# A change to a kernel

A Trainium2 kernel in Tile. Each change is traced through the code before it is run; then its result is given, and at the end why.

## The inputs

From the reference program:

~~~python
D_MODEL = 1024
BATCH = 1
SEQ = 256
DEPTH = 2
CONV_W = D_MODEL // 4
CONV_WIDTH = 31
DIFF_HEADS = 4
DIFF_HD = D_MODEL // 16
DIFF_VD = 2 * DIFF_HD
DN_HEADS = 4
DN_HD = D_MODEL // 16
DN_CONV = 5
DN_CHUNK = 64
Q_BLOCK = 128
ROPE_THETA = 10000.0
MIX_WIDTH = CONV_W + DIFF_HEADS * DIFF_VD + DN_HEADS * DN_HD
D_FF = 11 * D_MODEL // 4
N_EXPERTS = 8
TOP_K = 2
D_FF_EXPERT = 7 * D_MODEL // 2
N_DENSE = (DEPTH + 1) // 2
N_MOE = DEPTH // 2
DEEPNORM_ALPHA = (2 * DEPTH) ** 0.25
DEEPNORM_BETA = (8 * DEPTH) ** -0.25
LN_EPS = 1e-5
PROJ_SIZES = (2 * CONV_W,
              DIFF_HEADS * 2 * DIFF_HD,
              DIFF_HEADS * 2 * DIFF_HD,
              DIFF_HEADS * DIFF_VD,
              3 * DN_HEADS * DN_HD,
              DN_HEADS * DN_HD,
              2 * DN_HEADS,
              2 * DN_HEADS)
PROJ_DIM = sum(PROJ_SIZES)
DEPTH_2 = 1
GRID_W = 64
N_HEADS = 8
N_KV_HEADS = 2
HEAD_DIM = 64
GQA_GROUP = N_HEADS // N_KV_HEADS
LRU_BLOCKS = 8
LRU_C = 8.0
def setup_inputs(seed=0):
    out = dict(first_inputs(seed))
    for name, value in second_inputs(seed + 1).items():
        if name != "x":
            out[name + "_2"] = value
    return out
def setup_inputs(seed=0):
    import zlib
    import numpy as np
    out = dict(_drawn_inputs(seed))
    spreads = {}
    factors = {'conv_dw_b': 2.954,
     'conv_ln_g': 5.244,
     'conv_ln_b': 4.141,
     'diff_subln_g': 4.656,
     'dn_norm_g': 8.0,
     'norm1_g_2': 3.325,
     'q_norm_g_2': 25.804,
     'k_norm_g_2': 29.026,
     'ba_f_2': 64.0,
     'bx_f_2': 33.913,
     'ba_b_2': 64.0,
     'bx_b_2': 46.804,
     'norm2_g_2': 14.404,
     'up_conv_b_2': 29.499,
     'final_g_2': 7.941,
     'lru_conv_b_2': 7.78}
    for name, (base, spread) in spreads.items():
        noise = np.random.default_rng([zlib.crc32(name.encode()), seed]).standard_normal(out[name].shape)
        drawn = base * np.exp(spread * noise) if base else spread * noise
        out[name] = __import__('jax').numpy.asarray(drawn.astype(out[name].dtype))
    for name, factor in factors.items():
        out[name] = (out[name] * factor).astype(out[name].dtype)
    return out
~~~

## The kernel

This version passes the check below. Parts that the changes do not touch are left out, as marked.

~~~python
import math
from contextlib import ExitStack, nullcontext
import numpy as np
import concourse.bass as bass
import concourse.tile as tile
from concourse import mybir
from concourse._compat import with_exitstack
F32 = mybir.dt.float32
F32R = mybir.dt.float32r
I32 = mybir.dt.int32
AF = mybir.ActivationFunctionType
OP = mybir.AluOpType
AX = mybir.AxisListType
PSUM = bass.MemoryType.PSUM
S = 256
D = 1024
P = 128
# ... lines 18 to 28 left out
WIDE = 192
MORE = 3
KT = D // P
ALPHA = 4.0 ** 0.25
LN_EPS = 1e-5
UNIT = 4 * 272
CONST_COLS = {}
def constants():
# ... lines 37 to 39 left out
    same = half[:, None] == half[None, :]
    m = np.arange(64)
    out = []
    def put(name, a):
# ... lines 44 to 84 left out
class K:
    def __init__(self, tc, ctx, a):
        self.tc, self.ctx, self.a = tc, ctx, a
        self.nc = tc.nc
        self.V, self.A, self.G, self.T = self.nc.vector, self.nc.scalar, self.nc.gpsimd, self.nc.tensor
        self.const = self.pool("const", 1)
        self.wp = self.pool("wp", 1)
        self.xp = self.pool("xp", 1)
        self.ps = ctx.enter_context(tc.tile_pool(name="ps", bufs=1, space=PSUM))
        self.n = 0
        self.chunk = 0
        self.raws = [(self.wp, 3)]
# ... lines 97 to 104 left out
    def pool(self, name, bufs):
        return self.ctx.enter_context(self.tc.tile_pool(name=name, bufs=bufs))
# ... lines 107 to 111 left out
    def c(self, name, pat=None, **kw):
        o, n = CONST_COLS[name]
        a, b, t = [x for x in self.cst if x[0] <= o < x[1]][-1]
        ap = t[:, o - a:o - a + n]
        return ap.rearrange(pat, **kw) if pat else ap
    def bank(self, tag="mm", bufs=None):
        self.n += 1
        bufs = bufs or 4
        return self.ps.tile([P, 512], F32, tag=tag, name=f"{tag}{self.n}", bufs=bufs)
    def load(self, ap, n=4096):
        src = self.raws[self.chunk % len(self.raws)]
        self.chunk += 1
        raw = src[0].tile([P, 4096], F32, tag="raw", name=f"raw{self.chunk}", bufs=src[1]) if isinstance(src, tuple) else src
        self.nc.sync.dma_start(raw[:, :n], ap)
        return raw
    def split(self, src, shape, H=None, L=None, eng=None):
        self.n += 1
        hold = None
        if H is None:
            a, b = shape
            if self.hold:
                eng, hold = self.hold.pop(0)
            H = self.wp.tile([P, UNIT], F32R, tag="wH", name=f"wH{self.n}", bufs=4)[:, :a * b].rearrange(
                "p (a b) -> p a b", a=a)
            L = self.wp.tile([P, UNIT], F32R, tag="wL", name=f"wL{self.n}", bufs=4)[:, :a * b].rearrange(
                "p (a b) -> p a b", a=a)
        self.A.copy(H, src)
        with self.tc.issue_after(hold.ins) if hold else nullcontext():
            (eng or self.V).tensor_tensor(L, src, H.bitcast(F32), OP.subtract)
        return H, L
    def mm3(self, out, lh, ll, rh, rl, start, stop):
        self.T.matmul(out, lhsT=lh, rhs=rh, start=start, stop=False)
        self.T.matmul(out, lhsT=lh, rhs=rl, start=False, stop=False)
        return self.T.matmul(out, lhsT=ll, rhs=rh, start=False, stop=stop)
    def transpose(self, out, in_):
        n = in_.shape[0]
        self.tlast = self.T.transpose(out, in_, self.c("ident")[:n, :n])
    def rsqrt(self, out, src, scale, eps):
        self.V.tensor_scalar(out, src, scale, eps, op0=OP.mult, op1=OP.add)
        n = out.shape[1]
        return self.G.tensor_tensor(out, out, self.half_neg.to_broadcast([P, n]), OP.pow)
    def to_T(self, xn, HT, LT, width=D, t=None, tag="mm"):
# ... lines 154 to 157 left out
        else:
            for k in range(0, width // P, m):
# ... lines 160 to 165 left out
                last = self.V.tensor_tensor(LT[o], v, HT[o].bitcast(F32), OP.subtract)
# ... lines 167 to 170 left out
    def load_x(self, xT, xH, xL):
        for i in range(2):
            ks = slice(i * 4, i * 4 + 4)
# ... lines 174 to 180 left out
    def copy(self, name, out, in_):
        e = self.step(name)
        (e.copy if e is self.A else e.tensor_copy)(out, in_)
    def scale(self, name, out, in_, by):
        e = self.step(name)
        e.mul(out, in_, by) if e is self.A else e.tensor_scalar(out, in_, by, None, op0=OP.mult)
    def proj_T2(self, b, src, xH, xL, pat=None):
        for j in range(2):
            H, L = self.split(src[:, :, j * P:j * P + P], (KT, P), eng=self.unit_eng(pat))
            for k in range(KT):
                last = self.mm3(b[:, j * 256:j * 256 + 256], H[:, k], L[:, k], xH[:, k, :], xL[:, k, :], k == 0,
                                k == KT - 1)
        return last
    def proj_nat(self, outs, src, m, xH, xL, k0=0, first=0, last=KT - 1, pat=None):
        n, N = src.shape[1:]
        for j0 in range(0, n, m):
            H, L = self.split(src[:, j0:j0 + m], (m, N), eng=self.unit_eng(pat))
# ... lines 198 to 202 left out
    def layer_norm(self, r, t, g, b, add=None):
        V = self.V
# ... lines 205 to 227 left out
    def rms(self, xn, t, g, dst, add=None):
# ... lines 229 to 241 left out
    def warm(self, n, after=None):
        b = self.bank()
        z = self.zero[:, None, :].to_broadcast([P, 4, P])
        with self.tc.issue_after(after.ins) if after else nullcontext():
            for i in range(n):
                last = self.T.matmul(b.rearrange("p (a b) -> p a b", a=4), lhsT=self.zero, rhs=z, start=i == 0, stop=i == n - 1)
        return last
    def finish(self, xn, p, mm, HT, LT, after=None):
# ... lines 250 to 259 left out
        V = self.V
        ax, ex, z2 = (self.sm(list(x.shape), tag + c, 1) for c in "abc")
        V.scalar_tensor_tensor(ax, x, -1.0, x, op0=OP.mult, op1=OP.max)
        self.A.activation(ex, ax, AF.Exp, scale=-1.0)
        V.tensor_scalar(ax, ex, 2.0, None, op0=OP.add)
# ... lines 265 to 270 left out
        V.scalar_tensor_tensor(out, out, 1.0, ex, op0=OP.add, op1=OP.mult)
        V.tensor_scalar(ax, x, 0.0, None, op0=OP.max)
        V.scalar_tensor_tensor(out, out, 2.0, ax, op0=OP.mult, op1=OP.add)
    def sm(self, shape, tag, bufs=4):
        self.n += 1
        return self.mp.tile(shape, F32, tag="sm_" + tag, name=f"sm_{tag}{self.n}", bufs=bufs)
    def wk(self, cols, tag, bufs):
        self.n += 1
        return self.mp.tile([P, cols], F32, tag=tag, name=f"{tag}{self.n}", bufs=bufs)
    def mixer(self, layer, xn, xH, xL, after):
        V, A, G, T, a = self.V, self.A, self.G, self.T, self.a
# ... lines 282 to 284 left out
        def part(o, cols):
            r = self.load(w_in[P * o:P * (o + KT * cols)].rearrange("(p n) -> p n", p=P), KT * cols)
            return r[:, 0:KT * cols].rearrange("p (k f) -> p k f", k=KT)
# ... lines 288 to 324 left out
        held = None
# ... lines 326 to 335 left out
        acc = [[self.bank("acc") for n in range(2)] for t in range(2)]
# ... lines 337 to 342 left out
        after = after()
# ... lines 344 to 358 left out
    def gates(self, rows, shared):
        V, A, G, T = self.V, self.A, self.G, self.T
# ... lines 361 to 376 left out
        V.tensor_scalar(beta, beth, 1.0, 0.5, op0=OP.add, op1=OP.mult)
        V.tensor_scalar(beth, beta, 0.5, None, op0=OP.mult)
# ... lines 379 to 381 left out
        shared.update(beta=beta, beth=beth, g=g, mb=mb, E=E)
# ... lines 383 to 406 left out
    def deltanet(self, kz, qv, pp, rows, yH, yL, shared):
        V, A, G, T = self.V, self.A, self.G, self.T
# ... lines 409 to 447 left out
        def chunks(w, dst, m):
            bs = [self.bank("acc"), self.bank("acc")]
            for e in range(2):
                r = slice(e * 64, e * 64 + 64)
                for t in range(2):
                    for hp in range(2):
                        for h2 in range(2):
                            cs = slice(t * P + h2 * 64, t * P + h2 * 64 + 64)
                            o = (t * 2 + hp) * 64
                            T.matmul(bs[e][h2 * 64:h2 * 64 + 64, o:o + 64], lhsT=kT[r, hp, cs], rhs=w[r, hp, cs],
                                     start=True, stop=True)
            for e in range(2):
                ev = lambda ap: ap.rearrange("p (d r e m) -> p d r e m", d=2, e=2, m=64)[:, :, :, e]
                kv = bs[e][:, None, 0:256].rearrange("p o (r m) -> p o r m", m=64).to_broadcast([P, 2, 4, 64])
                V.tensor_tensor(ev(dst), kv, ev(m), OP.mult)
# ... lines 463 to 547 left out
        for r in range(8):
            for q in range(4):
                up = q % 2 == 0
                s = r if up else 8 + r
                src = qs[q + 1] if up else qs[q - 1]
# ... lines 553 to 592 left out
        V.tensor_scalar(eG8, eG, 0.125, None, op0=OP.mult)
# ... lines 594 to 618 left out
        for d in range(2):
# ... lines 620 to 623 left out
            for h2 in range(2):
                src = b[hv[h2]].rearrange("p (t n) -> p t n", t=2)
# ... lines 626 to 629 left out
        for h2 in range(2):
            hs = hv[h2]
# ... lines 632 to 644 left out
        for st in range(4):
# ... lines 646 to 659 left out
            if st < 3:
                Sn = self.wk(256, "S", 2).rearrange("p (d e n) -> p d e n", d=2, e=2)
                for d, (t, h2, hs) in enumerate(where):
                    if st:
                        V.tensor_tensor(Sn[:, d], St[:, d], dS[:, h2, d, t, :, None].to_broadcast([P, 2, 64]), OP.mult)
                    for h in range(4):
                        T.matmul(xb[h2][hv[h % 2], 128 + (h // 2) * 64:192 + (h // 2) * 64], lhsT=kd[hs, d * 8 + t * 4 + h],
                                 rhs=vnew[hs, h // 2, h % 2], start=True, stop=True)
# ... lines 668 to 672 left out
            for d, (t, h2, hs) in enumerate(where):
                for h in range(4):
                    e, c = h % 2, (t * 2 + h // 2) * 64
                    if st:
                        T.matmul(o[e][hs, c:c + 64], lhsT=qdT[hv[e], d, t, h // 2, hs], rhs=St[hv[e], d, h // 2],
                                 start=False, stop=st == 3 and e != h2 and h >= 2)
                    c += 256 * (e != h2)
                    T.matmul(o[h2][hs, c:c + 64], lhsT=QK[hs, d * 8 + t * 4 + h], rhs=vnew[hs, h // 2, e],
# ... lines 681 to 688 left out
        for h2 in range(2):
            self.copy("oc", o4[hv[h2], ::1 - 2 * h2], b4(h2, o[h2]))
# ... lines 691 to 705 left out
    def conv_branch(self, raw, xH, xL, pp, yH, yL, layer):
        V, A, G, T = self.V, self.A, self.G, self.T
        cb = []
        raw = raw()
        for u in range(2):
            b = self.bank()
            self.proj_T2(b, raw[:, :, u * 256:u * 256 + 256], xH, xL, pat=PATS[layer][4])
            cb.append(b.rearrange("p (j s) -> p j s", j=2))
# ... lines 714 to 721 left out
        A.activation(th, cb[1], AF.Tanh, scale=0.5)
# ... lines 723 to 725 left out
        acc = cv()
        yield
        prod = self.wk(1024, "t32", 1).rearrange("p (k s) -> p k s", k=4)
        for j in range(2):
            tw = w[:, j * 31:j * 31 + 31]
            A.activation(acc[:, j], cp[:, j, 15:271], AF.Identity, scale=tw[:, 15:16], bias=wb[:, j:j + 1])
# ... lines 732 to 735 left out
            else:
                for k0, n in ((0, 4), (4, 4), (8, 4), (12, 3), (16, 4), (20, 4), (24, 4), (28, 3)):
                    win = cp[:, j, k0:k0 + 256]
                    win = bass.AP(tensor=win.tensor, offset=win.offset, ap=[win.ap[0], [1, n], [1, 256]])
# ... lines 740 to 759 left out
        for t in range(2):
            ts = slice(t * P, (t + 1) * P)
# ... lines 762 to 765 left out
        for j in range(2):
            A.activation(th[:, j], acc[:, j], AF.Tanh, scale=hg[:, j:j + 1], bias=hg[:, 2 + j:3 + j])
            A.activation(u[:, j], acc[:, j], AF.Identity, scale=g[:, j:j + 1], bias=lb[:, j:j + 1])
        V.scalar_tensor_tensor(u, th, 1.0, u, op0=OP.add, op1=OP.mult)
# ... lines 770 to 773 left out
        self.split(v, None, yH[:, 0:2], yL[:, 0:2])
    def diff_attention(self, raws, xH, xL, rows, lambda_init, yH, yL, layer):
        V, A, G, T = self.V, self.A, self.G, self.T
# ... lines 777 to 782 left out
        V.reduce_sum(l2, pr, axis=AX.X)
# ... lines 784 to 787 left out
        for i in range(2):
            bs = [self.bank(), self.bank()]
            self.proj_nat(bs, raws(i), 2, xH, xL, pat=PATS[layer][1 + i])
            dst = self.wk(1024, "aT", 2).rearrange("p (h s) -> p h s", h=4)
            for t in range(2):
# ... lines 793 to 802 left out
                self.copy(f"rot{i}", dst[:, :, t * P:(t + 1) * P], b.rearrange("p (h s) -> p h s", h=4))
            qkT.append(dst)
# ... lines 805 to 807 left out
        self.proj_nat(bs, raws(2), 2, xH, xL, pat=PATS[layer][3])
        v = self.wk(1024, "av", 1).rearrange("p (t n) -> p t n", t=2)
        for t in range(2):
            self.copy("vv", v[:, t], bs[t])
        yield
        for t in range(2):
            for hp in range(2):
                if t + hp:
                    yield last
                hs = slice(2 * hp, 2 * hp + 2)
# ... lines 818 to 828 left out
                for h in range(2):
                    for m in range(2):
                        A.activation(pt[:, m, h], sh[m][:, h], AF.Exp, bias=mx[:, m, h:h + 1], scale=0.125,
# ... lines 832 to 841 left out
                self.copy("pT", pT, sh[0])
                for h in range(2):
                    for k in range(2):
                        last = T.matmul(ob[:, h * P:(h + 1) * P], lhsT=pT[:, h, k * P:(k + 1) * P],
# ... lines 846 to 852 left out
                for h in range(2):
                    ds = slice(h * P, (h + 1) * P)
                    V.scalar_tensor_tensor(yd[:, ds], ob[:, ds], rs[:, h:h + 1], gs, op0=OP.mult, op1=OP.mult)
                    self.transpose(sb[0][:, ds], yd[:, ds])
                o = (slice(None), slice(4 + 2 * hp, 6 + 2 * hp), slice(t * P, (t + 1) * P))
                self.split(sb[0][:, 0:256].rearrange("p (k s) -> p k s", k=2), None, yH[o], yL[o])
        yield last
    def ffn_wide(self, xH, xL, chunks, post, after):
        acc = [[self.bank("acc") for n in range(2)] for t in range(2)]
        total = sum(c[0] for c in chunks) // 2
        units, pend = [], []
        def down(items, after=None):
            HL = [(i, j, hH, hL, self.split(src[:, j:j + 1], (1, D))) for hH, hL, src, i in items for j in range(2)]
            for t in range(2):
                ts = slice(t * P, (t + 1) * P)
                for n in range(2):
                    for i, j, hH, hL, (H, L) in HL:
                        ns = slice(n * 512, n * 512 + 512)
                        mm = self.mm3(acc[t][n], hH[:, j, ts], hL[:, j, ts], H[:, 0, ns], L[:, 0, ns],
                                 i == 0 and j == 0, i == total - 1 and j == 1)
                if after:
                    after(t, acc[t], mm)
        f0 = 0
        for nf, pa, pb, pd in chunks:
            cols = nf * P
            ra, rb, rd = (self.load(p, KT * cols) for p in (pa, pb, pd))
            ra, rb = (r[:, :KT * cols].rearrange("p (k f) -> p k f", k=KT) for r in (ra, rb))
            rd = rd[:, :KT * cols].rearrange("p (f d) -> p f d", d=D)
            for u in range(nf // 2):
                banks = []
                for r in (ra, rb):
                    b = self.bank()
                    self.proj_T2(b, r[:, :, u * 256:u * 256 + 256], xH, xL)
                    banks.append(b)
                h = post(banks[0], banks[1], f0 + 2 * u)
                self.n += 1
                hH = self.mp.tile([P, 2, S], F32R, tag="hH", name=f"hH{self.n}", bufs=2)
                hL = self.mp.tile([P, 2, S], F32R, tag="hL", name=f"hL{self.n}", bufs=2)
                self.split(h, None, hH, hL)
                units.append((hH, hL, rd[:, 2 * u:2 * u + 2], len(units)))
                if 1 < len(units) < total:
                    down(units[-2:-1])
            f0 += nf
        down(units[-2:], after)
    def swiglu(self, ba, bb, f):
        s = self.wk(512, "ff", 3)
        self.A.activation(s, ba, AF.Silu)
        self.V.tensor_tensor(s, s, bb, OP.mult)
        return s.rearrange("p (j s) -> p j s", j=2)
    def logits(self, t, xH, xL):
# ... lines 903 to 905 left out
        ts = slice(t * P, (t + 1) * P)
        for k in range(KT):
            self.T.matmul(bv, lhsT=xH[:, k, ts], rhs=self.rr[:, k], start=k == 0, stop=False)
            last = self.T.matmul(bv, lhsT=xL[:, k, ts], rhs=self.rr[:, k], start=False, stop=k == KT - 1)
        if t == 1 and WARM[2]:
            self.warm(WARM[2], last)
    def route(self):
        V, A, G, T, a = self.V, self.A, self.G, self.T, self.a
# ... lines 914 to 920 left out
        self.consts(self.mp, CONST_COLS["split2"], CONSTS.shape[1])
# ... lines 922 to 928 left out
        A.copy(lg, bv[:, :, 0:8])
# ... lines 930 to 933 left out
        def pick(dst, src, mx):
            V.reduce_max(mx, src, axis=AX.X)
            V.tensor_tensor(eq, src, bc(mx), OP.is_equal)
# ... lines 937 to 940 left out
            V.scalar_tensor_tensor(dst, dst, 0.0, eq, op0=OP.is_equal, op1=OP.mult)
# ... lines 942 to 947 left out
        V.tensor_scalar(g1, e2, 1.0, None, op0=OP.add)
        V.reciprocal(g1, g1)
        V.tensor_tensor(e2, e2, g1, OP.mult)
        V.tensor_tensor(comb, sel1, bc(g1), OP.mult)
        V.tensor_tensor(l2, sel, bc(e2), OP.mult)
        V.tensor_tensor(comb, comb, l2, OP.add)
        V.tensor_tensor(sel, sel, sel1, OP.add)
        V.tensor_copy(zs[:, 1], sel[:, 0])
        V.tensor_tensor(zs[:, 2], sel[:, 0], sel[:, 1], OP.add)
        b = self.bank()
        T.matmul(b[:, 0:24], lhsT=self.c("before"), rhs=selz, start=True, stop=False)
        T.matmul(b[:, 0:24], lhsT=self.c("ones"), rhs=zs, start=False, stop=True)
        place = s8("place")
        V.scalar_tensor_tensor(place, b[:, 0:16].rearrange("p (t e) -> p t e", t=2), 1.0, sel, op0=OP.add, op1=OP.mult)
        V.tensor_scalar(place, place, -1.0, None, op0=OP.add)
        cnt = take([P, 8])
        V.tensor_copy(cnt, b[:, 16:24])
        c7 = cnt[:, 1:8]
        ahead, tie = take([P, 7, 7]), take([P, 7, 7])
        ca, cb = c7[:, None, :].to_broadcast([P, 7, 7]), c7[:, :, None].to_broadcast([P, 7, 7])
        V.tensor_tensor(ahead, ca, cb, OP.is_gt)
        V.tensor_tensor(tie, ca, cb, OP.is_equal)
        V.tensor_tensor(tie, tie, self.c("low8", "p (e f) -> p e f", e=8)[:, 0:7, 0:7], OP.mult)
        V.tensor_tensor(ahead, ahead, tie, OP.add)
        rank = take([P, 7])
        V.reduce_sum(rank, ahead, axis=AX.X)
        io = self.c("iota")
        R = ahead
        V.tensor_tensor(R, rank[:, None, :].to_broadcast([P, 7, 7]), io[:, 0:7, None].to_broadcast([P, 7, 7]), OP.is_equal)
        def by_rank(dst, src, n):
            for i in range(n):
                V.tensor_tensor(tie, R, src(i)[:, None, :].to_broadcast([P, 7, 7]), OP.mult)
                V.reduce_sum(dst(i), tie, axis=AX.X)
        ids, ns = take([P, 7]), take([P, 7])
        by_rank(lambda i: ids, lambda i: io[:, 1:8], 1)
        idi = self.xp.tile([P, 8], I32, name="idi")
        V.tensor_copy(idi[:, 0:7], ids)
        pl, cm = self.xp.tile([P, 2, 8], F32, name="pl"), s8("cm")
        V.tensor_copy(pl[:, :, 0:1], place[:, :, 0:1])
        V.tensor_copy(cm[:, :, 0:1], comb[:, :, 0:1])
        by_rank(lambda i: pl[:, i, 1:8], lambda i: place[:, i, 1:8], 2)
        by_rank(lambda i: cm[:, i, 1:8], lambda i: comb[:, i, 1:8], 2)
# ... lines 990 to 1037 stand in the diff
                self.transpose(b[:, t * P:(t + 1) * P], oh[:, t, sl].bitcast(F32))
            for t in range(2):
                T.matmul(b[:, 256:258], lhsT=oh[:, t, sl], rhs=cmp_[:, t, r], start=t == 0, stop=t == 1)
            o = self.mp.tile([P, S], F32R, tag="ohT", name=f"ohT{self.n}", bufs=2)
            V.tensor_copy(o, b[:, 0:S])
            ohT.append(o)
            gc = self.sm([P, 2], "gc")
            V.tensor_copy(gc, b[:, 256:258])
            V.tensor_tensor(gc[:, 0:1], gc[:, 0:1], gc[:, 1:2], OP.add)
            gcs.append(gc)
        yield
        for i, (gc, acc) in enumerate(zip(gcs, accs())):
            h = tile(D, "rscr" if i else "yH")
            h = [h[:, ns] for ns in half]
            l = [self.wk(512, "ff", 3).bitcast(F32R) for n in half] if i else [tile(D, "yL")]
            l = l if i else [l[0][:, ns] for ns in half]
            for n in range(2):
                A.activation(h[n], acc[n], AF.Copy, scale=gc[:, 0:1])
                V.scalar_tensor_tensor(l[n], acc[n], gc[:, 0:1], h[n].bitcast(F32), op0=OP.mult, op1=OP.subtract)
            ys.append((h, l))
        yield
        for t in range(2):
            for n in range(2):
                b = self.bank()
                for i in range(len(slots)):
                    for j, y in enumerate(ys[i]):
# ... lines 1064 to 1153 stand in the diff
        self.raws, self.chunk = [(self.wp, 3)] * 3 + [(self.mp, MORE)] * MORE, 0
        xnH = self.mp.tile([P, 2, D], F32R, tag="xnH", name="xnH")
        xnL = self.mp.tile([P, 2, D], F32R, tag="xnL", name="xnL")
        with self.tc.issue_after(self.last.ins):
# ... lines 1158 to 1184 stand in the diff
        mm = self.warm(WARM[3]) if WARM[3] else None
        for t in range(2):
            self.layer_norm(xn, t, g, b)
        for t in range(2):
            p, *_ = self.rms(xn, t, g2, h)
        xH, xL = self.xT_tiles("b2")
        self.finish(h, p, mm, xH, xL)
        return xH, xL, ahead
    def block2_loads(self, n0, n1):
        parts = {"l": [(0, 512)], "q": [(512, 512), (1024, 256)], "y": [(1280, 512)]}
        order = sorted(parts, key=ORDER2.index)
        raws = []
        for g in order:
            for o, n in parts[g]:
                if n0 <= len(raws) < n1:
                    r = self.load(self.a["w_in2"][P * KT * o:P * KT * (o + n)].rearrange("(p n) -> p n", p=P), KT * n)
                    raws.append((g, r[:, 0:KT * n].rearrange("p (k f) -> p k f", k=KT)))
                else:
                    raws.append((g, None))
        return [r for r in raws if r[1] is not None]
    def block2_in(self, xn, xH, xL, ahead):
        V, A, G, T, a = self.V, self.A, self.G, self.T, self.a
        lp = self.mp.tile([P, 44], F32, tag="lp", name="lp")
        A.dma_start(lp, a["lru_p"])
        gr = self.mp.tile([P, 128], F32, tag="gr", name="gr")
        A.dma_start(gr, a["qk_g"].partition_broadcast(P))
        self.consts(self.mp, CONST_COLS["split"], CONST_COLS["split2"])
        lw = self.mp.tile([P, 16, P], F32, tag="lw", name="lw")
        A.dma_start(lw, a["lru_w"])
        yH, yL = self.xT_tiles("b2y")
        left = self.block2_loads(3, 4)
        raws = lambda g: [r for n, r in ahead + left if n == g]
        gy = self.wk(1024, "gy", 1).rearrange("p (j s) -> p j s", j=4)
        gens = {
            "y": self.lru_gate(raws("y")[0], xH, xL, gy),
            "l": self.lru(raws("l")[0], xH, xL, yH, yL, lp, lw, gy),
            "q": self.gqa(*raws("q"), xH, xL, yH, yL, gr),
        }
        for g in ORDER2:
            next(gens[g], None)
        for g in gens:
            assert next(gens[g], 0) == 0, g
        acc = [[self.bank("acc") for n in range(2)] for t in range(2)]
        wos = [self.load(a["w_out2"][n])[:, :4096].rearrange("p (k f) -> p k f", k=KT) for n in range(2)]
# ... lines 1229 to 1231 left out
        HL = [(n, k, self.split(wos[n][:, k:k + 2], (2, 512))) for n in range(2) for k in (0, 2)]
        h = self.wk(2048, "h2", 1).rearrange("p (t d) -> p t d", t=2)
        g, rms = self.row(a["rows2"][1]), []
        for t in range(2):
            ts = slice(t * P, (t + 1) * P)
            for n, k, (H, L) in HL:
                for j in range(2):
                    mm = self.mm3(acc[t][n], yH[:, k + j, ts], yL[:, k + j, ts], H[:, j], L[:, j], False, k + j == 3)
            rms.append(self.rms(xn, t, g, h, lambda n, r: V.tensor_tensor(r, r, acc[t][n], OP.add)))
            p = next(rms[t])
        for r in rms:
            list(r)
        self.finish(h, p, mm, yH, yL)
        return h, yH, yL
    def block2(self, xn, xH, xL, ahead):
        V, A, G, T, a = self.V, self.A, self.G, self.T, self.a
        h, xH, xL = self.block2_in(xn, xH, xL, ahead)
        up = self.mp.tile([P, 48 * 4], F32, tag="upp", name="upp")
        A.dma_start(up, a["up_p"])
        cw = up[:, 0:144].rearrange("p (f k) -> p f k", k=3)
        def post(bg, bv, f):
            outs = []
            for b, f0 in ((bg, f), (bv, f + 24)):
                s = self.wk(1024, "l4", 8)[:, 0:512]
                for j in range(2):
                    d, sr, fj = s[:, j * 256:j * 256 + 256], b[:, j * 256:j * 256 + 256], f0 + j
                    A.activation(d, sr, AF.Identity, scale=cw[:, fj, 1:2], bias=up[:, 144 + fj:145 + fj])
                    V.scalar_tensor_tensor(d[:, 1:], sr[:, :-1], cw[:, fj, 0:1], d[:, 1:], op0=OP.mult, op1=OP.add)
                    V.scalar_tensor_tensor(d[:, :-1], sr[:, 1:], cw[:, fj, 2:3], d[:, :-1], op0=OP.mult, op1=OP.add)
                outs.append(s)
# ... lines 1262 to 1266 left out
        def after(t, acc, mm):
            rms.append(self.rms(xn, t, g, h, lambda n, r: V.tensor_tensor(r, r, acc[n], OP.add)))
            next(rms[t])
# ... lines 1270 to 1280 left out
    def lru(self, rx, xH, xL, yH, yL, lp, lw, gy):
        V, A, G, T, a = self.V, self.A, self.G, self.T, self.a
        cw, cb, gb, lam = lp[:, 0:16], lp[:, 16:20], lp[:, 20:36], lp[:, 36:44]
        t4 = lambda tag="l4", bufs=8: self.wk(1024, tag, bufs).rearrange("p (j s) -> p j s", j=4)
        xc = t4("xc", 1)
        for u in range(2):
            b = self.bank("acc")
            self.proj_T2(b, rx[:, :, u * 256:u * 256 + 256], xH, xL, pat=PATS2[1])
            for j in range(2):
                jj, src = 2 * u + j, b[:, j * 256:j * 256 + 256]
                d = xc[:, jj]
                w = lambda i: cw[:, jj * 4 + i:jj * 4 + i + 1]
                A.activation(d, src, AF.Identity, scale=w(2), bias=cb[:, jj:jj + 1])
                for i in (0, 1, 3):
                    off = i - 2
                    lo, hi = max(0, -off), S - max(0, off)
                    V.scalar_tensor_tensor(d[:, lo:hi], src[:, lo + off:hi + off], w(i), d[:, lo:hi], op0=OP.mult, op1=OP.add)
# ... lines 1298 to 1301 left out
        V.tensor_scalar(gh, gb, 0.5, None, op0=OP.mult)
# ... lines 1303 to 1307 left out
        for d in range(2):
            for g in range(2):
                for u in range(2):
                    b = self.bank("acc")
                    for j in range(2):
                        i = (d * 2 + g) * 4 + 2 * u + j
                        T.matmul(b[:, j * 256:j * 256 + 256], lhsT=lw[:, i], rhs=xc[:, 2 * u + j], start=True, stop=True)
                        A.activation(ri[d][g][:, 2 * u + j], b[:, j * 256:j * 256 + 256], AF.Tanh, bias=gh[:, i:i + 1], scale=0.5)
            for j in range(4):
                s = sc[:, 0, d * 4 + j:d * 4 + j + 1]
                A.activation(ths[d][:, j], ri[d][0][:, j], AF.Tanh, scale=s, bias=s)
            for j in range(4):
                ae, s = ri[d][0][:, j], sc[:, 1, d * 4 + j:d * 4 + j + 1]
                A.activation(ae, ae, AF.Exp, scale=s, bias=s)
# ... lines 1322 to 1324 left out
        hs = []
        for d in range(2):
# ... lines 1327 to 1330 left out
            st = 0 if d == 0 else S - 1
# ... lines 1332 to 1334 left out
            for j in range(4):
                rv = slice(None) if d == 0 else slice(None, None, -1)
                V.tensor_tensor_scan(th[:, j, rv], ae[:, j, rv], sq[:, j, rv], 0.0, OP.mult, OP.add)
            hs.append(th)
            yield
        V.tensor_tensor(hs[0], hs[0], hs[1], OP.add)
        V.scalar_tensor_tensor(hs[0], hs[0], 0.5, gy, op0=OP.mult, op1=OP.mult)
        self.split(hs[0], None, yH[:, 4:8], yL[:, 4:8])
    def gqa(self, rq, rkv, xH, xL, yH, yL, gr):
        V, A, G, T, a = self.V, self.A, self.G, self.T, self.a
        tabs = []
        for i in range(2):
# ... lines 1347 to 1353 left out
            tabs.append((cg, sg))
        def normed(b, t, n, tab):
# ... lines 1356 to 1366 left out
            for x in range(2):
                xs = slice(x * 32, x * 32 + 32)
# ... lines 1369 to 1380 left out
        for t in range(2):
# ... lines 1382 to 1385 left out
            A.copy(qT[:, :, t * P:(t + 1) * P], b.rearrange("p (j s) -> p j s", j=4))
# ... lines 1387 to 1389 left out
        for t in range(2):
            A.copy(v[:, t], bs[t][:, 128:256])
# ... lines 1392 to 1394 left out
            A.copy(kT[:, t * P:(t + 1) * P], b[:, 0:P])
        for t in range(2):
            for jp in range(2):
# ... lines 1398 to 1410 left out
                for e in range(2):
                    for i in range(2):
                        A.activation(pt[:, e, i], s4[e][:, i], AF.Exp, bias=mx[:, e, i:i + 1], scale=0.125,
                                     accum_out=sm[:, e, i:i + 1])
                for e in range(2):
                    for i in range(2):
                        for k in range(2):
                            ks = slice(k * P, k * P + P)
                            self.transpose(s4[e][:, i, ks], pt[:, e, i, ks])
                    (V.tensor_copy, A.copy)[e](pT[:, e], s4[e])
# ... lines 1421 to 1433 left out
                o = (slice(None), slice(jp, 4, 2), slice(t * P, (t + 1) * P))
                self.split(yt, None, yH[o], yL[o])
@with_exitstack
def forward(ctx, tc, a):
# ... lines 1438 to 1440 left out
    xn = k.xp.tile([P, 2, D], F32, name="xn")
    lnr = a["ln"]
    for layer in range(2):
        with tc.tile_pool(name=f"mix{layer}", bufs=1, reuse_waits="tile") as k.mp:
            xH, xL = k.mixer(layer, xn, xH, xL, lambda: k.after_mixer(layer, xn))
        with tc.tile_pool(name=f"ffn{layer}", bufs=1, reuse_waits="tile") as k.mp:
            if layer == 0:
                f, chunks, o = a["ffn"], [], 0
                for nf in (4, 4, 4, 4, 4, 2):
                    n = P * nf * D
                    chunks.append([nf] + [f[o + j * n:o + j * n + n].rearrange("(p n) -> p n", p=P) for j in range(3)])
# ... lines 1452 to 1454 left out
                def after(t, acc, mm):
                    p = k.add_norm(xn, t, acc, g, b)
                    if t == 1:
                        k.finish(xn, p, mm, nH, nL)
                k.ffn_wide(xH, xL, chunks, k.swiglu, after)
                xH, xL = nH, nL
            else:
                xH, xL, ahead = k.moe(xn)
    with tc.tile_pool(name="b2", bufs=1, reuse_waits="tile") as k.mp:
        k.block2(xn, xH, xL, ahead)
def tiles(w, cols, groups=None):
    k, n = w.shape
    w = w.reshape(k // P, P, n).transpose(1, 0, 2)
    return [np.ascontiguousarray(w[:, :, o:o + m]).reshape(-1) for o, m in cols]
# ... lines 1469 to 1471 left out
def pack(i):
    f = {k: np.asarray(v) for k, v in i.items()}
    out = {"cst": CONSTS}
    x = f["x"][0]
    out["xT"] = np.ascontiguousarray(x.T.reshape(KT, P, S).transpose(1, 0, 2))
    out["xn"] = np.ascontiguousarray(x.reshape(2, P, D).transpose(1, 0, 2))
    w_in, mp, mr, wo = [], [], [], []
    for l in range(2):
        w = f["w_in"][l]
        c, q, k, v, dn, z, ba = (slice(a, b) for a, b in
# ... lines 1482 to 1484 left out
        w_in.append(np.concatenate(tiles(w2, [(512, 256), (0, 512), (768, 272)] + [(1040 + 512 * j, 512) for j in range(4)])))
        mp.append(np.concatenate([a.reshape(P, -1) for a in (
            chan(f["conv_dw"][l]), chan(f["conv_dw_b"][l]), chan(f["conv_ln_g"][l]), chan(f["conv_ln_b"][l]),
            chan(f["dn_conv"][l]), f["conv_pw"][l].reshape(2, P, 256).transpose(1, 0, 2))], 1))
        mr.append(np.concatenate([f["dn_norm_g"][l], f["dn_a_log"][l].ravel(), f["dn_dt_bias"][l].ravel(),
# ... lines 1490 to 1492 left out
        wo.append(np.stack([t.reshape(P, 4096) for t in tiles(o, [(0, 512), (512, 512)])]))
    out["w_in"], out["mix_p"], out["mix_r"], out["w_o"] = (np.ascontiguousarray(np.stack(a)) for a in (w_in, mp, mr, wo))
    out["ln"] = np.ascontiguousarray(np.stack([f["ln1_g"], f["ln1_b"], f["ln2_g"], f["ln2_b"]], 1))
    def gated(wa, wb, wd, nfs):
        parts, o = [], 0
        for nf in nfs:
            n = nf * P
            parts += tiles(wa[:, o:o + n], [(0, n)]) + tiles(wb[:, o:o + n], [(0, n)])
            parts.append(np.ascontiguousarray(wd[o:o + n].reshape(nf, P, D).transpose(1, 0, 2)).reshape(-1))
            o += n
        return np.concatenate(parts)
    out["ffn"] = gated(f["ffn_w1"][0], f["ffn_w3"][0], f["ffn_w2"][0], (4, 4, 4, 4, 4, 2))
    out["router"] = np.ascontiguousarray(f["router_w"][0].reshape(KT, P, 8).transpose(1, 0, 2))
# ... lines 1506 to 1543 left out
~~~

## The check

Each version is built for the chip and then run in the instruction-level simulator with its race detector on. The run must end, and the outputs must be finite and agree with the reference within bounds. A version can fail by a data race, a semaphore race, a deadlock, NaN or inf, wrong values, a read of memory that it has not written, or a refusal by the build. The simulator fills memory that was never written with NaN and refuses most reads of bytes that still belong to an earlier tile. Tile gives a tile its slot at its first write; tiles of one tag take their slots in the order in which the code first writes them, while other ready work may be reordered; a deadlock over slots is found when the kernel is built.

## Change 1, to the kernel above

~~~diff
--- before.py
+++ after.py
@@ -990,48 +990,51 @@
         by_rank(lambda i: ns, lambda i: c7, 1)
         V.tensor_tensor(ns[:, 1:2], ns[:, 1:2], cnt[:, 0:1], OP.max)
         V.scalar_tensor_tensor(ns[:, 1:2], ns[:, 0:1], P - WIDE, ns[:, 1:2], op0=OP.add, op1=OP.max)
+        V.scalar_tensor_tensor(ns[:, 1:2], ns[:, 3:4], 64.0, ns[:, 1:2], op0=OP.add, op1=OP.max)
         V.tensor_copy(idi[:, 7:8], ns[:, 1:2])
         cmp_ = self.xp.tile([P, 2, 8, 2], F32R, name="combp")
         A.copy(cmp_[:, :, :, 0], cm)
         V.tensor_tensor(cmp_[:, :, :, 1], cm, cmp_[:, :, :, 0].bitcast(F32), OP.subtract)
         return pl, cmp_, idi
-    def gather(self, xnH, xnL, pl, cols, wide=False, into=None):
+    def gather(self, xnH, xnL, pl, parts, into=None):
         V, A, T = self.V, self.A, self.T
-        w = [P, WIDE - P, WIDE - P] if wide else [S // len(cols)] * len(cols)
         if into is None:
             self.n += 1
             into = [self.mp.tile([P, 2, S], F32R, tag="oh", name=f"oh{self.n}", bufs=2), *self.xT_tiles(f"g{self.n}")]
         oh, gH, gL = into
         for t in range(2):
-            for i, (r, slot0) in enumerate(cols):
-                last = V.tensor_scalar(oh[:, t, sum(w[:i]):sum(w[:i + 1])], self.c("iota")[:, 0:w[i]], float(slot0),
-                                       pl[:, t, r:r + 1], op0=OP.add, op1=OP.is_equal)
-        if not wide and cols[0] == (0, 0):
+            for over, r, slot0 in parts:
+                for o in ((P, P + 64) if over else (0,)):
+                    last = V.tensor_scalar(oh[:, t, o:o + (64 if over else P)], self.c("iota")[:, 0:64 if over else P],
+                                           float(slot0), pl[:, t, r:r + 1], op0=OP.add, op1=OP.is_equal)
+        if parts[0] == (False, 0, 0):
             self.hold = [(self.V, last)] * HOLD0
-        for k in range(0, KT, 2):
+        c0 = P if parts[0][0] else 0
+        w = P * (not parts[0][0]) + 64 * parts[-1][0]
+        m = 4 if w <= P else 2
+        for k in range(0, KT, m):
+            ks = slice(k, k + m)
             for src, low in ((xnH, False), (xnL, True)):
                 b = self.bank()
-                for kk in range(2):
+                v = b.rearrange("p (k s) -> p k s", k=m)[:, :, 0:w]
+                for kk in range(m):
                     for t in range(2):
-                        T.matmul(b[:, kk * 256:kk * 256 + 256], lhsT=src[:, t, (k + kk) * P:(k + kk + 1) * P], rhs=oh[:, t],
+                        T.matmul(v[:, kk], lhsT=src[:, t, (k + kk) * P:(k + kk + 1) * P], rhs=oh[:, t, c0:c0 + w],
                                  start=t == 0, stop=t == 1)
-                v = b.rearrange("p (k s) -> p k s", k=2)
-                ks = slice(k, k + 2)
                 if not low:
-                    n = WIDE if wide else S
-                    A.copy(gH[:, ks, 0:n], v[:, :, 0:n])
-                elif wide:
-                    V.tensor_copy(gL[:, ks, 0:P], v[:, :, 0:P])
-                    V.tensor_copy(gH[:, ks, WIDE:S], v[:, :, WIDE:S])
+                    A.copy(gH[:, ks, c0:c0 + w], v)
                 else:
-                    V.tensor_copy(gL[:, ks], v)
-        return oh, gH, gL
-    def scatter(self, oh, cmp_, r, slots, accs, xacc, scale=1.0):
+                    if c0 == 0:
+                        V.tensor_copy(gL[:, ks, 0:P], v[:, :, 0:P])
+                    if c0 + w > P:
+                        V.tensor_copy(gH[:, ks, P + 64:S], v[:, :, w - 64:w])
+        return into
+    def scatter(self, oh, cmp_, slots, accs, xacc, scale=1.0):
         V, A, T = self.V, self.A, self.T
         tile = lambda n, tag: self.mp.tile([P, n], F32R, tag=tag, name=f"{tag}{self.n}", bufs=1)
         half = [slice(n * 512, n * 512 + 512) for n in range(2)]
         ohT, gcs, ys = [], [], []
-        for sl in slots:
+        for r, sl in slots:
             self.n += 1
             b = self.bank()
             for t in range(2):
@@ -1064,90 +1067,130 @@
                         T.matmul(b, lhsT=ohT[i][:, t * P:(t + 1) * P], rhs=y[n], start=i == 0 and j == 0,
                                  stop=i == len(slots) - 1 and j == 1)
                 V.scalar_tensor_tensor(xacc[:, t, half[n]], xacc[:, t, half[n]], scale, b, op0=OP.mult, op1=OP.add)
-    def experts(self, jobs, cmp_, xacc):
+    def experts(self, groups, xnH, xnL, pl, cmp_, xacc, between=None):
         V, A, T = self.V, self.A, self.T
-        over = slice(P, 2 * P)
-        pend = None
+        main, over = slice(0, P), slice(P, 2 * P)
+        state = {}
         def mm2(out, lh, rh, rl, start, stop):
             T.matmul(out, lhsT=lh, rhs=rh, start=start, stop=False)
             T.matmul(out, lhsT=lh, rhs=rl, start=False, stop=stop)
-        def down(job, c, hH, hL, hO, rd):
-            wide = job[4]
+        def down(job, c, hs, rd):
+            rd = rd.rearrange("p (f d) -> p f d", d=D)
             if c == 0:
-                self.acc = [[self.bank("acc") for n in range(2)] for i in range(1 + wide)]
-            rd = rd.rearrange("p (f d) -> p f d", d=D)
+                for o in hs:
+                    state["acc"][o] = [self.bank("acc") for n in range(2)]
             for j in range(4):
                 H, L = self.split(rd[:, j:j + 1], (1, D))
                 for n in range(2):
                     ns = slice(n * 512, n * 512 + 512)
                     ends = (c == 0 and j == 0, c == 6 and j == 3)
-                    self.mm3(self.acc[0][n], hH[:, j], hL[:, j], H[:, 0, ns], L[:, 0, ns], *ends)
-                    if wide:
-                        mm2(self.acc[1][n], hO[:, j], H[:, 0, ns], L[:, 0, ns], *ends)
-        def scatter(job, oh):
-            return self.scatter(oh, cmp_, job[0], [job[3], over] if job[4] else [job[3]], lambda: self.acc, xacc, job[5])
-        got, rest = jobs[0][2](), None
-        for i, job in enumerate(jobs):
-            r, w, gather, sl, wide, scale = job
-            if gather:
-                oh, gH, gL = got
-            for c in range(7):
-                raws = [self.load(w(c, j)) for j in range(2)]
-                rd = pend and self.load(pend[0][1](pend[1], 2))
-                put = pend and pend[1] == 6 and scatter(pend[0], pend[3])
-                if put:
+                    for o, h in hs.items():
+                        acc = state["acc"][o][n]
+                        if o:
+                            mm2(acc, h[:, j], H[:, 0, ns], L[:, 0, ns], *ends)
+                        else:
+                            self.mm3(acc, h[0][:, j], h[1][:, j], H[:, 0, ns], L[:, 0, ns], *ends)
+        steps = [(g, j, c) for g in groups for j, c in g[2]]
+        first = {id(g): (g[2][0], g[2][-1]) for g in groups}
+        pend, rest, into = None, None, None
+        def gather(g, only=None):
+            nonlocal into
+            parts = sorted(p for w, ps in g[0] for p in ps) if only is None else only
+            into = self.gather(xnH, xnL, pl, parts, into if only and only[0][0] else None)
+        def flush(p):
+            (g, j, c), hs, rd, put = p
+            down(j, c, hs, rd)
+            if put:
+                next(put)
+            return put
+        late = None
+        for n, (g, j, c) in enumerate(steps):
+            w, parts = g[0][j]
+            if between and g is groups[1]:
+                between()
+                between = None
+            if (j, c) == first[id(g)][0]:
+                if len(g) > 3:
+                    gather(g, g[3])
+                    late = [p for p in sorted(p for w_, ps in g[0] for p in ps) if p not in g[3]]
+                elif n == 0:
+                    gather(g)
+                oh, gH, gL = into
+            if late and late[0] in parts:
+                gather(g, late)
+                late = None
+            raws = [self.load(w(c, i)) for i in range(2)]
+            put = None
+            if pend:
+                (g0, j0, c0), hs = pend
+                rd = self.load(g0[0][j0][0](c0, 2))
+                if (j0, c0) == first[id(g0)][1]:
+                    slots = [(r, over if o else main) for o, r, s in sorted(p for w_, ps in g0[0] for p in ps)]
+                    put = self.scatter(state["oh"], cmp_, slots, lambda: [state["acc"][o] for o in sorted(state["acc"])],
+                                       xacc, g0[1])
                     next(put)
-                banks, others = [], []
-                for j in range(2):
+            banks, others = [], []
+            kinds = [o for o, r, s in parts]
+            for i in range(2):
+                if False in kinds:
                     banks.append(self.bank())
-                    if wide:
-                        others.append(self.bank())
-                    x = raws[j].rearrange("p (k f) -> p k f", k=KT)
-                    for k in range(KT):
-                        if k % 2 == 0:
-                            H, L = self.split(x[:, k:k + 2], (2, 512))
-                        self.mm3(banks[j], gH[:, k, sl], gL[:, k, sl], H[:, k % 2], L[:, k % 2], k == 0, k == KT - 1)
-                        if wide:
-                            mm2(others[j], gH[:, k, over], H[:, k % 2], L[:, k % 2], k == 0, k == KT - 1)
-                    if j == 0 and rest:
-                        list(rest)
-                        rest = None
+                if True in kinds:
+                    others.append(self.bank())
+                x = raws[i].rearrange("p (k f) -> p k f", k=KT)
+                for k in range(KT):
+                    if k % 2 == 0:
+                        H, L = self.split(x[:, k:k + 2], (2, 512))
+                    ends = (k == 0, k == KT - 1)
+                    if banks:
+                        self.mm3(banks[i], gH[:, k, main], gL[:, k, main], H[:, k % 2], L[:, k % 2], *ends)
+                    if others:
+                        mm2(others[i], gH[:, k, over], H[:, k % 2], L[:, k % 2], *ends)
+                if i == 0 and rest:
+                    list(rest)
+                    rest = None
+            if banks:
                 s = self.wk(512, "ff", 3)
                 A.activation(s, banks[0], AF.Silu)
                 V.tensor_tensor(s, s, banks[1], OP.mult)
-                if wide:
-                    so = [self.wk(512, "ff", 3) for j in range(2)]
-                    A.copy(so[0], others[0])
-                    V.tensor_copy(so[1], others[1])
-                if c == 6 and i + 1 < len(jobs) and jobs[i + 1][2]:
-                    got = jobs[i + 1][2]()
-                if pend:
-                    down(pend[0], pend[1], *pend[2], rd)
-                if put:
-                    next(put)
-                    rest = put
+            if others:
+                so = [self.wk(512, "ff", 3) for i in range(2)]
+                A.copy(so[0], others[0])
+                V.tensor_copy(so[1], others[1])
+            if n + 1 < len(steps) and steps[n + 1][0] is not g and len(steps[n + 1][0]) < 4:
+                gather(steps[n + 1][0])
+            if pend:
+                rest = flush(((g0, j0, c0), hs, rd, put))
+            if (j, c) == first[id(g)][0]:
+                state.update(acc={}, oh=oh)
+            hs = {}
+            self.n += 1
+            if banks:
                 b = self.bank()
-                for j in range(4):
-                    self.transpose(b[:, j * P:(j + 1) * P], s[:, j * P:(j + 1) * P])
-                self.n += 1
+                for i in range(4):
+                    self.transpose(b[:, i * P:(i + 1) * P], s[:, i * P:(i + 1) * P])
                 hH = self.mp.tile([P, 4, P], F32R, tag="hH", name=f"hH{self.n}", bufs=1)
                 hL = self.mp.tile([P, 4, P], F32R, tag="hL", name=f"hL{self.n}", bufs=1)
-                hO = None
                 self.split(b.rearrange("p (f s) -> p f s", f=4), None, hH, hL)
-                if wide:
-                    b = self.bank()
-                    for j in range(2):
-                        for f in range(4):
-                            T.matmul(b[:, j * 256 + f * 64:j * 256 + f * 64 + 64], lhsT=so[j][:, f * P:(f + 1) * P],
-                                     rhs=self.c("fold"), start=True, stop=True)
-                    s = self.wk(512, "ff", 3)[:, 0:256]
-                    A.activation(s, b[:, 0:256], AF.Silu)
-                    V.tensor_tensor(s, s, b[:, 256:512], OP.mult)
-                    hO = self.mp.tile([P, 4, P], F32R, tag="hO", name=f"hO{self.n}", bufs=1)
-                    self.split(s.rearrange("p (f s) -> p f s", f=4), None, hO[:, :, 0:64], hO[:, :, 64:P])
-                pend = (job, c, (hH, hL, hO), oh)
-        down(pend[0], pend[1], *pend[2], self.load(w(6, 2)))
-        list(scatter(pend[0], pend[3]))
+                hs[False] = (hH, hL)
+            if others:
+                b = self.bank()
+                for i in range(2):
+                    for f in range(4):
+                        T.matmul(b[:, i * 256 + f * 64:i * 256 + f * 64 + 64], lhsT=so[i][:, f * P:(f + 1) * P],
+                                 rhs=self.c("fold"), start=True, stop=True)
+                s = self.wk(512, "ff", 3)[:, 0:256]
+                A.activation(s, b[:, 0:256], AF.Silu)
+                V.tensor_tensor(s, s, b[:, 256:512], OP.mult)
+                hO = self.mp.tile([P, 4, P], F32R, tag="hO", name=f"hO{self.n}", bufs=1)
+                self.split(s.rearrange("p (f s) -> p f s", f=4), None, hO[:, :, 0:64], hO[:, :, 64:P])
+                hs[True] = hO
+            pend = ((g, j, c), hs)
+        (g0, j0, c0), hs = pend
+        rd = self.load(g0[0][j0][0](c0, 2))
+        slots = [(r, over if o else main) for o, r, s in sorted(p for w_, ps in g0[0] for p in ps)]
+        put = self.scatter(state["oh"], cmp_, slots, lambda: [state["acc"][o] for o in sorted(state["acc"])], xacc, g0[1])
+        down(j0, c0, hs, rd)
+        list(put)
     def moe(self, xn):
         V, A, nc, a = self.V, self.A, self.nc, self.a
         w = a["moe"]
@@ -1158,27 +1201,33 @@
             for t in range(2):
                 self.split(xn[:, t], None, xnH[:, t], xnL[:, t], eng=self.G)
         pl, cmp_, idi = self.route()
-        regs = [None] + [nc.sync.value_load(idi[0:1, r:r + 1], min_val=0, max_val=7) for r in range(7)]
+        regs = {}
         def part(r):
             if r == 0:
                 return lambda c, j: w[0, c, j]
-            return lambda c, j: w[bass.ds(regs[r], 1), c, j].rearrange("o p n -> (o p) n")
-        halves = [slice(0, P), slice(P, 2 * P)]
-        def gather(*cols, wide=False):
-            return lambda: self.gather(xnH, xnL, pl, cols, wide)
-        most = nc.values_load(idi[0:1, 7:8], min_val=0, max_val=S)
-        jobs = [(0, part(0), gather((0, 0), (0, P)), halves[0], False, ALPHA),
-                (1, part(1), gather((1, 0), (1, P), (1, P), wide=True), halves[0], True, 1.0)]
-        jobs += [(r, part(r), None if r % 2 else gather((r, 0), (r + 1, 0)), halves[r % 2], False, 1.0) for r in range(2, 8)]
-        self.experts(jobs, cmp_, xn)
+            def ap(c, j):
+                if r not in regs:
+                    regs[r] = nc.sync.value_load(idi[0:1, r - 1:r], min_val=0, max_val=7)
+                return w[bass.ds(regs[r], 1), c, j].rearrange("o p n -> (o p) n")
+            return ap
+        def pair(n, o, scale, order=None, now=None):
+            order = order or [(j, c) for c in range(7) for j in range(2)]
+            g = ([(part(n[0]), [(False, *n)]), (part(o[0]), [(True, *o)])], scale, order)
+            return g if now is None else (*g, now)
+        most = []
+        chunks = lambda j: [(j, c) for c in range(7)]
+        lead = [(0, 0), (0, 1)] + [x for c in range(5) for x in ((1, c), (0, c + 2))] + [(1, 5), (1, 6)]
+        self.experts([pair((0, 0), (4, 0), ALPHA, lead, [(False, 0, 0)]), pair((2, 0), (5, 0), 1.0),
+                      ([(part(1), [(False, 1, 0), (True, 1, P)])], 1.0, chunks(0)),
+                      pair((3, 0), (6, 0), 1.0), ([(part(7), [(True, 7, 0)])], 1.0, chunks(0))], xnH, xnL, pl, cmp_, xn,
+                     lambda: most.append(nc.values_load(idi[0:1, 7:8], min_val=0, max_val=S)))
         self.raws = [(self.wp, 3)]
         ahead = self.block2_loads(0, 3)
         g = self.row(a["ln"][1, 2], "rscr")
         self.raws = [(self.mp, MORE)]
-        with self.tc.If(most > P):
-            rest = [[(0, P), (2, P)], [(3, P), (1, WIDE)]]
-            self.experts([(cols[i][0], part(cols[i][0]), None if i else gather(*cols), halves[i], False, 1.0)
-                          for cols in rest for i in range(2)], cmp_, xn)
+        with self.tc.If(most[0] > P):
+            self.experts([pair((0, P), (4, 64), 1.0), pair((2, P), (5, 64), 1.0), pair((3, P), (6, 64), 1.0),
+                          pair((1, WIDE), (7, 64), 1.0)], xnH, xnL, pl, cmp_, xn)
         self.raws = [(self.wp, 3)]
         b, g2 = self.row(a["ln"][1, 3], "yL"), self.row(a["rows2"][0], "yH")
         h = self.mp.tile([P, 2, D], F32, tag="xnH", name="h1", bufs=1)
~~~

### Trace

1. Hunks in order.
   - `route` adds one `scalar_tensor_tensor` on `ns[:, 1:2]`, reading `ns[:, 3:4]`.
   - `gather` takes `parts` of (over, r, slot0). It touches the tags `oh` and those of `xT_tiles`, and "mm" banks viewed with m=4 or m=2.
   - `scatter` takes (r, slice) slots.
   - `experts` is rewritten around steps (group, j, c). It touches "acc" banks held in `state["acc"]`, the tags `ff`, `hH`, `hL` and `hO`, and the raw slots.
   - `moe` loads registers lazily, moves `values_load` into a callback, and builds five main groups plus four inside the `If`.

2. `route`. `by_rank` writes all seven columns of `ns`, so `ns[:, 3:4]` is the count of rank 4, written before the read. The value becomes max(n2, cnt0, n1+128-192, n4+64). "> 128" therefore means n2>128, cnt0>128, n1>192 or n4>64. Ranks are sorted, so rank 3 is covered by n2 and ranks 5 to 7 by n4. With 512 assignments in all, and ranks 1 to 4 each at least n4, n4 is at most 128. The value stays below S=256. The operands are fp32 columns in SBUF on the Vector engine, legal.

3. Coverage. The main groups take expert 0 slots 0-127, ranks 2 and 3 slots 0-127, rank 1 slots 0-127 and 128-191, and ranks 4 to 7 slots 0-63. The `If` takes expert 0, ranks 2 and 3 from 128 (128 wide), rank 1 from 192, and ranks 4 to 7 slots 64-127. No token is missed or repeated. Unselected tokens have place -1, which iota plus a nonnegative slot0 never equals. ALPHA is on the first group only, and each group scatters once over all of `xacc`.

4. `gather`, pair case: parts (False,2,0),(True,5,0). `c0`=0, `w`=128+64=192, m=2. `oh` is written at 0:128, 128:192 and 192:256. The matmul reads `oh[:, t, 0:192]` into `v[:, kk]`, 192 columns of a 256-column half bank. The high pass writes `gH[:, ks, 0:192]`. The low pass writes `gL[:, ks, 0:128]` and `gH[:, ks, 192:256]` from `v[:, :, 128:192]`. Everything read later is covered.
   Each two-matmul group in the bank ends before the next starts, so a `start` that clears the bank's bits spoils nothing: the Trainium skill's PSUM page says the bits are cleared, not the data.

5. `gather`, lead case. The first call has parts [(False,0,0)]: w=128, m=4, four 128-column pieces fill 512; `gH` and `gL` get 0:128. The late call has [(True,4,0)]: `c0`=128, w=64, m=4, pieces of 128 with 64 used; `gH` gets 128:192 (high) and 192:256 (low, from `v[:, :, 0:64]`). `into if only and only[0][0] else None` reuses the same three tiles for the late call and makes new ones for the first. Does step (1,0) come after the late call? At n=2, `late[0] in parts` holds, and the gather precedes that step's matmuls. Closed.

6. `gather`, the last main group, [(True,7,0)]. Only the over columns of `oh` and `gH` are written; `gL` is never written. Is any unwritten part read? `banks` is empty because `False in kinds` is false, so `gL` and main `gH` are untouched. `scatter` gets `(7, over)` and reads `oh[:, t, 128:256]`, both halves of which were written. A tile takes its slot at its first write, so the unwritten `gL` asks for none. The body of `xT_tiles` is left out. No printed line reads it.

7. Order of `experts`. Lead is (0,0),(0,1),(1,0),(0,2),...,(1,4),(0,6),(1,5),(1,6). Every chunk 0-6 of both j occurs once, in order. `down` opens banks at c==0 for the kinds in `hs`: (0,0) is flushed at n=1 and opens two "acc" banks, (1,0) is flushed at n=3 and opens two more, four in all, the allotment. `ends` sets start at c=0, j=0 and stop at c=6, j=3 per kind.
   At a group's first step the old group's last pend is flushed, then `next(put)` calls the lambda, which still sees the old `state["acc"]`; `state.update(acc={}, oh=oh)` comes after the flush. The scatter's first `next(put)` reads `state["oh"]`, also still the old one. Sorted kinds (False, True) match the sorted slots.
   `rest` is consumed after i==0 of the following step, before new "acc" banks are opened.

8. `hH`, `hL`, `hO` have one buffer each. The flush that reads the old `hs` is written before the new ones, in every step. Closed.

9. `ff` has three buffers. In a pair's first step `s` is live while the scatter takes two for `l` of i=1: three in total, fits. At the rank-1 group's first step, `s`, `so[0]`, `so[1]` are live, and the flush with `put` asks for two more `l` tiles, because the preceding group has two slots. Does this deadlock?
   `l[0]` needs the slot of `s`, whose last readers are four transposes written after the flush. Those transposes read `s` and the identity, and write a fresh "mm" bank. The four "mm" banks of this step are freed by the Silu, the multiply and the two `so` copies, all written before `l`. So the transposes do not depend on `l`, and as ready work they may be scheduled ahead. They free `s` for `l[0]`; the fold matmuls need another "mm" bank and free `so[0]` for `l[1]` and `so[1]` for the next `s`. The bank holding the transposes is read by the `hH`/`hL` split, and `hH` waits only for `down`'s matmuls, which do not use `l`. The wait graph has no cycle, though V must hold `l` back.

10. The last main group's first step holds `so[0]`, `so[1]` and asks for two `l`: `l[0]` takes the third slot, `l[1]` waits for `so[0]`, freed by the fold matmuls, then `s` takes that of `so[1]`. The next step's list(rest) frees both `l` before its `so` tiles. No cycle. Inside the `If` every group is a pair: the first step needs three. Closed.

11. Raw slots. Each step loads two, then `rd` of the pending step; use follows the same order. With MORE=3 in the `If`, the third load takes the third slot, and the next two wait on tiles whose splits are already written. Closed.

12. Registers. `regs[r]` is filled at first use: 4, 2, 5, 1, 3, 6, 7 in the main call, so all seven exist before the `If` and none is created inside it. `idi[0:1, r - 1:r]` is the column the old list used. The earlier loads for expert 0 need no register, and freeing their raw slots needs `route`, which writes `idi`; the sync queue waits on nothing behind itself. `most` is filled at the second group, before `most[0]` is read; the callback is absent in the `If`.

13. `self.hold` is set when `parts[0] == (False, 0, 0)`, once, with `last` the main one-hot on V; the held subtracts are on V behind it. No new tag or larger tile appears, so no space sum is needed.

14. Weighing. Coverage, columns, accumulation flags and generator order all close. The riskiest new access is the `l` pair in `ff` at the rank-1 group's first step, five tiles over three slots; it closes by `self.transpose(b[:, i * P:(i + 1) * P], s[:, i * P:(i + 1) * P])`, which needs nothing from `l`. A lesser doubt is the never-written `gL` of the last group, which nothing reads. The forecast is that the version passes, with a build deadlock over `ff` as the likeliest alternative.

Verdict before the run: it passes the check (chance of passing: 75 in 100).

### Result

The version deadlocked.

~~~text
DeadlockException: Deadlock detected!
Tile rscr2141_16297 (needed by I-14214, BassTileConditionalBlock from kernel.py::1228) is waiting for a slot of tag 'rscr' of pool 'ffn1' (bufs=1); all of that tag's slots are held by row1836_14212.
Tile raw340_22157 (needed by I-22158, InstDMACopy from kernel.py::125) is waiting for a slot of tag 'raw' of pool 'wp' (bufs=3); all of that tag's slots are held by raw169_14206, raw170_14208, raw171_14210.
If the tiles on a line above must be live at the same time, raise bufs= for their tag or give some of them another tag.
  line 1589, in kernel: with tile.TileContext(nc) as tc:
~~~

## Trying a fix

The conditional block I-14214 needs rscr2141_16297, but the one `rscr` slot is held by row1836_14212. That row is `g = self.row(a["ln"][1, 2], "rscr")`, written before the `If` and read only by `layer_norm` after it. The old `If` passed one slot to each scatter. Its new `pair(...)` groups pass two, so `h = tile(D, "rscr" if i else "yH")` asks for `rscr` while `g` is live: the block waits for `g`, and the reader of `g` waits for the block. The other line follows: 168 main loads put `ahead` in raw169 to raw171, 168 more in the `If` make raw340 the `block2_loads(3, 4)` load, and it needs slots that block 2 alone frees. One repair is to keep `rscr` free until the `If` ends. Loading `g` beside `b` and `g2`, whose tags `yL` and `yH` the scatter also uses, does so without new space.

~~~diff
--- before.py
+++ after.py
@@ -1224,5 +1224,4 @@
         self.raws = [(self.wp, 3)]
         ahead = self.block2_loads(0, 3)
-        g = self.row(a["ln"][1, 2], "rscr")
         self.raws = [(self.mp, MORE)]
         with self.tc.If(most[0] > P):
@@ -1230,4 +1229,5 @@
                           pair((1, WIDE), (7, 64), 1.0)], xnH, xnL, pl, cmp_, xn)
         self.raws = [(self.wp, 3)]
+        g = self.row(a["ln"][1, 2], "rscr")
         b, g2 = self.row(a["ln"][1, 3], "yL"), self.row(a["rows2"][0], "yH")
         h = self.mp.tile([P, 2, D], F32, tag="xnH", name="h1", bufs=1)
~~~

With `g` first written after the `If`, every `rscr` tile of the main scatters and of the `If` can be released before it, and the readers of `g` still come later. No tile is added, so the space total stays. Inside the `If` a pair's first step needs `s` and two `l` tiles in the three `ff` slots. The remaining risk is a fault in the conditional block, or in the values, that the deadlock hid; it looks small. Chance of passing: 86 in 100.

The patched version passed the check.

The run confirms that the repair cures the build deadlock: the second part's `rscr` tile in the `If` no longer meets a held row, and the block 2 load gets its slot. It does not show behaviour on a chip, where the patched version was not run. The patch keeps the pairs and gives up only the early load of `g`, which can no longer overlap the conditional block. A separate tag for `g` would keep that, at the cost of space; it was not tried, and the printed lines do not show whether it fits. The bodies of `row` and `layer_norm` are left out, so that row1836 is `g` is read from the call's tag and the tile's name; the patch, which moves that call alone, bears it out.

## Why change 1 failed

The rule comes from Tile's slot allocation and the message: a slot is released only after its tile's last use. The block is scheduled as one unit, so each slot that it needs must be obtainable without work that has to follow the block. The reader of `g` has to follow it, because `layer_norm` reads `xn`, which the scatters in the block update.

On a chip. The build stops while the instructions are being ordered, so no program exists and nothing reaches a chip.

The trace in hindsight. Step 10 went wrong. "Inside the `If` every group is a pair: the first step needs three. Closed." counted only `ff`. A pair also sends `i` = 1 through `tile(D, "rscr" if i else "yH")`, and no step asked who holds `rscr` at that point.

The old `If` jobs carried `False` for wide, which showed that the two-slot path was new there.

Step 13 looked for new or larger tiles and missed an old tag requested at a new place. Step 2 says that the value stays below 256, but the count of one expert can be 256 when every token picks it; `max_val=S` allows for that, so nothing fails by it. Step 11 holds: the `If` loads from `self.mp`, while the tiles of `block2_loads` are in `self.wp`.

Step 14 ranked `ff` at the rank-1 group as the riskiest access. The message names no `ff` tile, and the patched version passed with that five-tile overlap unchanged, so steps 9 and 10 were right that the main call closes.

To carry over. When a change makes a conditional block take a new path through a helper, list each tag that path requests, and check whether tiles first written before the block, whose last use must come after it, leave the path enough of that tag's slots.
